# A change to a kernel

A Trainium2 kernel in Tile. Each change is traced through the code before it is run; then its result is given, and at the end why.

## The inputs

From the reference program:

~~~python
D_MODEL = 1024
BATCH = 1
SEQ = 256
DEPTH = 1
GRID_W = 64
D_MIX = D_MODEL
HEAD_DIM = 64
N_Q_HEADS = 8
N_KV_HEADS = 2
GQA_GROUP = N_Q_HEADS // N_KV_HEADS
ATTN_W = N_Q_HEADS * HEAD_DIM
KV_W = N_KV_HEADS * HEAD_DIM
LRU_W = D_MIX - ATTN_W
LRU_BLOCKS = 8
LRU_BW = LRU_W // LRU_BLOCKS
LRU_C = 8.0
CONV_W = 4
CONV_PAD_L = 2
ROPE_THETA = 10000.0
ROPE_HALF = HEAD_DIM // 2
Q_BLOCK = 128
N_EXPERTS = 32
TOP_K = 4
D_FF = D_MODEL
SWIGLU_ALPHA = 1.702
SWIGLU_LIMIT = 7.0
MOE_BLOCK = 256
NORM_EPS = 1e-5
IN_W = ATTN_W + 2 * KV_W + 2 * LRU_W
kernel_name = 'hybrid_attn_rglru_moe_encoder'
_drawn_inputs = setup_inputs
def setup_inputs(seed: int = 0) -> dict:
    key = jax.random.key(seed)
    ks = jax.random.split(key, 32)
    f32 = jnp.float32
    L = DEPTH
    def nrm(k, shape, fan_in):
        return jax.random.normal(k, shape, f32) * (fan_in ** -0.5)
    def gain(k, shape):
        return 1.0 + 0.05 * jax.random.normal(k, shape, f32)
    def bias(k, shape, s=0.01):
        return s * jax.random.normal(k, shape, f32)
    u = jax.random.uniform(ks[10], (L, 2, LRU_W), f32, minval=0.9, maxval=0.999)
    sgm = u ** (1.0 / LRU_C)
    lru_lam = jnp.log(sgm) - jnp.log1p(-sgm)
    return {
        'x': jax.random.normal(ks[0], (BATCH, SEQ, D_MODEL), f32),
        'norm1_g': gain(ks[1], (L, D_MODEL)),
        'w_in': nrm(ks[2], (L, D_MODEL, IN_W), D_MODEL),
        'q_norm_g': gain(ks[3], (L, HEAD_DIM)),
        'k_norm_g': gain(ks[4], (L, HEAD_DIM)),
        'conv_w': nrm(ks[5], (L, CONV_W, LRU_W), CONV_W),
        'conv_b': bias(ks[6], (L, LRU_W)),
        'lru_wa': nrm(ks[7], (L, 2, LRU_BLOCKS, LRU_BW, LRU_BW), LRU_BW),
        'lru_ba': bias(ks[8], (L, 2, LRU_W), 0.1),
        'lru_wi': nrm(ks[9], (L, 2, LRU_BLOCKS, LRU_BW, LRU_BW), LRU_BW),
        'lru_bi': bias(ks[11], (L, 2, LRU_W), 0.1),
        'lru_lam': lru_lam,
        'attn_out_g': gain(ks[12], (L, ATTN_W)),
        'lru_out_g': gain(ks[13], (L, LRU_W)),
        'w_out': nrm(ks[14], (L, D_MIX, D_MODEL), D_MIX),
        'norm2_g': gain(ks[15], (L, D_MODEL)),
        'w_router': nrm(ks[16], (L, D_MODEL, N_EXPERTS), D_MODEL),
        'b_router': bias(ks[17], (L, N_EXPERTS)),
        'w_gate': nrm(ks[18], (L, N_EXPERTS, D_MODEL, D_FF), D_MODEL),
        'b_gate': bias(ks[19], (L, N_EXPERTS, D_FF)),
        'w_up': nrm(ks[20], (L, N_EXPERTS, D_MODEL, D_FF), D_MODEL),
        'b_up': bias(ks[21], (L, N_EXPERTS, D_FF)),
        'w_down': nrm(ks[22], (L, N_EXPERTS, D_FF, D_MODEL), D_FF),
        'b_down': bias(ks[23], (L, N_EXPERTS, D_MODEL)),
        'final_g': gain(ks[24], (D_MODEL,)),
    }
def setup_inputs(seed=0):
    import zlib
    import numpy as np
    out = dict(_drawn_inputs(seed))
    spreads = {}
    factors = {'b_gate': 8.0, 'b_up': 23.963, 'b_down': 8.0}
    for name, (base, spread) in spreads.items():
        noise = np.random.default_rng([zlib.crc32(name.encode()), seed]).standard_normal(out[name].shape)
        drawn = base * np.exp(spread * noise) if base else spread * noise
        out[name] = __import__('jax').numpy.asarray(drawn.astype(out[name].dtype))
    for name, factor in factors.items():
        out[name] = (out[name] * factor).astype(out[name].dtype)
    return out
~~~

## The kernel

This version passes the check below.

~~~python
import math
from contextlib import ExitStack
import numpy as np
import concourse.bass as bass
import concourse.tile as tile
from concourse import mybir
from concourse.masks import make_identity
F32 = mybir.dt.float32
BF = mybir.dt.bfloat16
I32 = mybir.dt.int32
AF = mybir.ActivationFunctionType
OP = mybir.AluOpType
AX = mybir.AxisListType
PSUM = bass.MemoryType.PSUM
ET = mybir.EngineType
D = 1024
T = 256
NT = T // 128
KC = D // 128
NH = 8
NKV = 2
HD = 64
LW = 512
LC = LW // 128
E = 32
TOPK = 4
FF = 1024
IN_W = 1792
GRID_W = 64
RING = 19
LIMIT = 7.0
ALPHA = 1.702
def rope_table():
    m = HD // 4
    inv = np.float32(10000.0) ** (-np.arange(m, dtype=np.float32) / np.float32(m))
    tok = np.arange(T)
    pos = np.stack([tok // GRID_W, tok % GRID_W], 1).astype(np.float32)
    ang = (pos[:, :, None] * inv[None, None, :].astype(np.float32)).astype(np.float32)
    cs = np.stack([np.cos(ang), np.sin(ang)], 1).astype(np.float32)
    return np.ascontiguousarray(np.repeat(cs[:, :, :, None, :], 2, axis=3).reshape(T, 2, HD))
def bc(ap, shape):
    return ap.to_broadcast(shape)
def body(ctx, tc, A, out):
    nc = tc.nc
    V, S, G, PE = nc.vector, nc.scalar, nc.gpsimd, nc.tensor
    ring = ctx.enter_context(tc.tile_pool(name="ring", bufs=RING))
    cst = ctx.enter_context(tc.tile_pool(name="cst", bufs=1))
    ctx.enter_context(tc.manual_schedule())
    def slot(shape, dt=F32):
        return ring.tile(shape, dt, name="w", tag="w")
    x1 = slot([128, NT, D])
    x_d = A["x"][0].rearrange("(t p) d -> p t d", p=128)
    for t in range(NT):
        nc.sync.dma_start(x1[:, t, :], x_d[:, t, :])
    w_in_d = A["w_in"][0].rearrange("(k p) n -> p k n", p=128)
    wi = {}
    for i in (3, 4, 0, 1, 2, 5, 6):
        wi[i] = slot([128, KC, 256])
        nc.sync.dma_start(wi[i], w_in_d[:, :, i * 256:(i + 1) * 256])
    rows = [("conv_w", 16), ("conv_b", 4), ("lru_ba", 8), ("lru_bi", 8), ("lru_lam", 8),
            ("norm2_g", 8), ("attn_out_g", 4), ("lru_out_g", 4)]
    n1row = cst.tile([KC, 128], F32, name="n1row")
    nc.scalar.dma_start(n1row, A["norm1_g"][0].rearrange("(n p) -> n p", p=128))
    n1 = cst.tile([128, KC], F32, name="n1")
    prow = cst.tile([128, 128], F32, name="prow")
    G.memset(prow, 0.0)
    off = {}
    r0 = 0
    for nm, n in rows:
        a = A[nm][0]
        src = a.rearrange("(n p) -> n p", p=128) if len(a.shape) == 1 else a.rearrange("j (n p) -> (j n) p", p=128)
        nc.scalar.dma_start(prow[r0:r0 + n, :], src)
        off[nm] = r0
        r0 += n
    wr = cst.tile([128, KC, E], F32, name="wr")
    br = cst.tile([128, E], F32, name="br")
    xn2 = cst.tile([128, NT, D], F32, name="xn2")
    b3 = cst.tile([96, 2, FF], BF, name="b3")
    ident = cst.tile([128, 128], F32, name="ident")
    make_identity(nc, ident)
    magic = cst.tile([128, 20], I32, name="magic")
    V.memset(magic, 0x5F3759DF)
    ones = cst.tile([128, 128], F32, name="ones")
    V.memset(ones, 1.0)
    upper = cst.tile([128, 128], F32, name="upper")
    iota = cst.tile([128, 4, 64], F32, name="iota")
    emask = cst.tile([96, E], BF, name="emask")
    e4 = cst.tile([128, E], F32, name="e4")
    def late_constants():
        G.memset(upper, 1.0)
        G.affine_select(out=upper, in_=upper, pattern=[[1, 128]], compare_op=OP.is_gt, fill=0.0,
                        base=0, channel_multiplier=-1)
        G.iota(iota, pattern=[[1, 256]], base=1, channel_multiplier=0, allow_small_or_imprecise_dtypes=True)
        G.tensor_tensor(e4, ident[:, 0:32], ident[:, 32:64], OP.add)
        G.tensor_tensor(e4, e4, ident[:, 64:96], OP.add)
        G.tensor_copy(emask, e4[0:96])
        G.tensor_tensor(e4, e4, ident[:, 96:128], OP.add)
        nc.gpsimd.dma_start(wr, A["w_router"][0].rearrange("(k p) e -> p k e", p=128))
        nc.gpsimd.dma_start(br, A["b_router"].to_broadcast([128, E]))
    pos = cst.tile([128, NT, E], F32, name="pos")
    gates = cst.tile([128, NT, E], F32, name="gates")
    cnti = cst.tile([1, E], I32, name="cnti")
    prm = cst.tile([128, 128], F32, name="prm")
    def pcol(nm, i=0):
        return prm[:, off[nm] + i: off[nm] + i + 1]
    def pcols(nm, n, i=0):
        return prm[:, off[nm] + i: off[nm] + i + n]
    def rsqrt(pool, ss, n, scale, eps):
        v = pool.tile([128, n], F32, name=f"rs_v{n}")
        y = pool.tile([128, n], F32, name=f"rs_y{n}", bufs=4 if n < 20 else 1)
        q = pool.tile([128, n], F32, name=f"rs_q{n}")
        V.tensor_scalar(v, ss, scale, eps, op0=OP.mult, op1=OP.add)
        yi = y.bitcast(I32)
        V.tensor_scalar(yi, v.bitcast(I32), 1, None, op0=OP.logical_shift_right)
        V.tensor_tensor(yi, magic[:, :n], yi, OP.subtract)
        for _ in range(3):
            V.tensor_tensor(q, y, y, OP.mult)
            V.scalar_tensor_tensor(q, q, -0.5, v, op0=OP.mult, op1=OP.mult)
            V.scalar_tensor_tensor(y, q, 1.5, y, op0=OP.add, op1=OP.mult)
        return y
    w_out_d = A["w_out"][0].rearrange("(c k p) n -> c p k n", k=2, p=128)
    srcs = [A[n][0].rearrange("e (c k p) n -> e c p k n", k=2, p=128) for n in ("w_gate", "w_up", "w_down")]
    plan = [("o", 0, c) for c in (2, 3, 0, 1)] + [(m, e, c) for e in range(E) for m in range(3) for c in range(4)]
    loaded = {}
    def prefetch(n):
        for _ in range(n):
            m, e, c = plan.pop(0)
            s = slot([128, 2, D])
            nc.sync.dma_start(s, w_out_d[c] if m == "o" else srcs[m][e, c])
            loaded[m, e, c] = s
    def weights(m, e):
        while (m, e, 3) not in loaded:
            prefetch(1)
        return [loaded.pop((m, e, c)) for c in range(4)]
    gs = cst.tile([128, NT, 1], F32, name="gs")
    g = locals()
    front(tc, A, g)
    experts(tc, A, out, g)
def front(tc, A, g):
    nc = tc.nc
    V, S, G, PE = nc.vector, nc.scalar, nc.gpsimd, nc.tensor
    cst, slot, x1, wi = g["cst"], g["slot"], g["x1"], g["wi"]
    ident, ones, prm, prow = g["ident"], g["ones"], g["prm"], g["prow"]
    pcol, pcols, off, rsqrt = g["pcol"], g["pcols"], g["off"], g["rsqrt"]
    prefetch, weights = g["prefetch"], g["weights"]
    xn2, wr, br, b3 = g["xn2"], g["wr"], g["br"], g["b3"]
    n1 = g["n1"]
    pos, gates, cnti, upper, e4 = g["pos"], g["gates"], g["cnti"], g["upper"], g["e4"]
    with ExitStack() as ctx:
        fr = ctx.enter_context(tc.tile_pool(name="fr", bufs=1))
        pp = ctx.enter_context(tc.tile_pool(name="pf", bufs=8, space=PSUM))
        def ps(shape, dt=F32):
            return pp.tile(shape, dt, name="ps", tag="ps")
        wg = fr.tile([128, 2, 2, LC, 64], F32, name="wg")
        for kd_, nm in enumerate(("lru_wa", "lru_wi")):
            nc.gpsimd.dma_start(wg[:, kd_], A[nm][0].rearrange("d (c n) i j -> (n i) d c j", n=2))
        rope = fr.tile([128, NT, 2, HD], F32, name="rope")
        nc.gpsimd.dma_start(rope, A["rope"].rearrange("(t p) c d -> p t c d", p=128))
        qkg = fr.tile([128, 2, HD], F32, name="qkg")
        nc.gpsimd.dma_start(qkg[:, 0, :], A["q_norm_g"].to_broadcast([128, HD]))
        nc.gpsimd.dma_start(qkg[:, 1, :], A["k_norm_g"].to_broadcast([128, HD]))
        ss1 = fr.tile([128, NT], F32, name="ss1")
        xT = slot([128, KC, T])
        for t in range(NT):
            S.activation(xn2[:, t, :], x1[:, t, :], AF.Square, accum_out=ss1[:, t:t + 1])
        def x_trans(t):
            r = []
            for kg in range(2):
                p = ps([128, 4, 128])
                for k in range(4):
                    kk = kg * 4 + k
                    PE.transpose(p[:, k, :], x1[:, t, kk * 128:(kk + 1) * 128], ident)
                r.append(p)
            return r
        px = x_trans(0)
        pt = ps([128, KC])
        PE.transpose(pt, g["n1row"], ident[0:KC, 0:KC])
        V.tensor_copy(n1, pt)
        px += x_trans(1)
        for i, p in enumerate(px):
            t, kg = i // 2, i % 2
            V.tensor_tensor(xT[:, kg * 4:kg * 4 + 4, t * 128:(t + 1) * 128], p,
                            bc(n1[:, kg * 4:kg * 4 + 4, None], [128, 4, 128]), OP.mult)
        rstd1 = rsqrt(fr, ss1, NT, 1.0 / D, 1e-5)
        rbc = fr.tile([128, T], F32, name="rbc")
        bl = slot([32, 2, FF])
        nc.gpsimd.dma_start(bl[:, 0, :], A["b_gate"][0])
        nc.gpsimd.dma_start(bl[:, 1, :], A["b_up"][0])
        prefetch(4)
        xu = fr.tile([128, LC, 260], F32, name="xu")
        xc = fr.tile([128, LC, T], F32, name="xc")
        G.memset(xu, 0.0)
        g["late_constants"]()
        def proj_channel(i, h):
            p = ps([128, T])
            for k in range(KC):
                PE.matmul(p, lhsT=wi[i][:, k, h * 128:(h + 1) * 128], rhs=xT[:, k, :],
                          start=k == 0, stop=k == KC - 1)
            return p
        for c in range(LC):
            p = proj_channel(3 + c // 2, c % 2)
            if c == 0:
                pt = ps([128, 128])
                PE.transpose(pt, prow, ident)
                V.tensor_copy(prm, pt)
                pb = ps([128, NT, 128])
                for t in range(NT):
                    PE.matmul(pb[:, t, :], lhsT=bc(rstd1[:, t:t + 1], [128, 128]), rhs=ident, start=True, stop=True)
                S.activation(rbc, pb.rearrange("p a b -> p (a b)"), AF.Copy)
            V.tensor_tensor(xu[:, c, 2:2 + T], p, rbc, OP.mult)
            S.activation(xc[:, c, :], xu[:, c, 0:T], AF.Identity, scale=pcol("conv_w", c),
                         bias=pcol("conv_b", c))
            for j in range(1, 4):
                V.scalar_tensor_tensor(xc[:, c, :], xu[:, c, j:j + T], pcol("conv_w", j * LC + c),
                                       xc[:, c, :], op0=OP.mult, op1=OP.add)
        lam = pcols("lru_lam", 8)
        cc = fr.tile([128, 8], F32, name="cc")
        cch = fr.tile([128, 8], F32, name="cch")
        e1 = fr.tile([128, 8], F32, name="e1")
        e2 = fr.tile([128, 8], F32, name="e2")
        e3 = fr.tile([128, 8], F32, name="e3")
        S.activation(e1, lam, AF.Abs)
        S.activation(e1, e1, AF.Exp, scale=-1.0)
        V.tensor_scalar(e2, e1, 2.0, None, op0=OP.add)
        V.reciprocal(e2, e2)
        V.tensor_tensor(e1, e1, e2, OP.mult)
        V.tensor_tensor(e2, e1, e1, OP.mult)
        V.tensor_scalar(e3, e2, 1.0 / 17, 1.0 / 15, op0=OP.mult, op1=OP.add)
        for n in (13, 11, 9, 7, 5, 3, 1):
            V.tensor_tensor(e3, e3, e2, OP.mult)
            V.tensor_scalar(e3, e3, 1.0 / n, None, op0=OP.add)
        V.scalar_tensor_tensor(e3, e3, -8.0, e1, op0=OP.mult, op1=OP.mult)
        V.tensor_scalar(e2, lam, 0.0, 4.0, op0=OP.min, op1=OP.mult)
        V.tensor_tensor(cc, e3, e2, OP.add)
        V.tensor_scalar(cch, cc, 0.5, None, op0=OP.mult)
        hb = fr.tile([128, 16], F32, name="hb")
        V.tensor_scalar(hb, pcols("lru_ba", 16), 0.5, None, op0=OP.mult)
        tq = fr.tile([128, NT, 2, HD], F32, name="tq")
        G.tensor_scalar(qkg[:, 0, :], qkg[:, 0, :], HD ** -0.5, None, op0=OP.mult)
        for t in range(NT):
            G.tensor_tensor(tq[:, t], rope[:, t], bc(qkg[:, 0:1, :], [128, 2, HD]), OP.mult)
            G.tensor_tensor(rope[:, t], rope[:, t], bc(qkg[:, 1:2, :], [128, 2, HD]), OP.mult)
        tk = rope
        b2 = fr.tile([32, 2, FF], BF, name="b2")
        G.tensor_copy(b3[0:32], bl)
        G.tensor_tensor(bl, bl, b3[0:32], OP.subtract)
        G.tensor_copy(b2, bl)
        G.tensor_tensor(bl, bl, b2, OP.subtract)
        G.tensor_copy(b3[32:64], b2)
        G.tensor_copy(b3[64:96], bl)
        hq = slot([128, NT, 768])
        rr = slot([128, 3, 640])
        def proj_token(i):
            p = ps([128, NT, 256])
            for t in range(NT):
                for k in range(KC):
                    PE.matmul(p[:, t, :], lhsT=xT[:, k, t * 128:(t + 1) * 128], rhs=wi[i][:, k, :],
                              start=k == 0, stop=k == KC - 1)
            return p
        def evac_token(i, p):
            for t in range(NT):
                S.activation(hq[:, t, i * 256:(i + 1) * 256], p[:, t, :], AF.Copy, scale=rstd1[:, t:t + 1])
        def head_ss(lo, n, dst):
            for t in range(NT):
                S.activation(rr[:, 0, t * 256:t * 256 + n * HD], hq[:, t, lo:lo + n * HD], AF.Square)
                V.tensor_reduce(dst[:, t], rr[:, 0, t * 256:t * 256 + n * HD].rearrange("p (h d) -> p h d", d=HD),
                                axis=AX.X, op=OP.add)
        evac_token(2, proj_token(2))
        ssk = fr.tile([128, NT, NKV], F32, name="ssk")
        ssq = fr.tile([128, NT, NH], F32, name="ssq")
        kd = fr.tile([128, NT, NKV, 2, HD], F32, name="kd")
        head_ss(512, NKV, ssk)
        rk = rsqrt(fr, ssk.rearrange("p a b -> p (a b)"), NT * NKV, 1.0 / HD, 1e-6)
        for t in range(NT):
            kh = hq[:, t, 512:640].rearrange("p (h d) -> p h d", d=HD)
            V.tensor_tensor(kh, kh, bc(rk[:, t * 2:t * 2 + 2, None], [128, 2, HD]), OP.mult)
            a, b = rr[:, 1, 0:128], rr[:, 2, 0:128]
            for x_, u in ((a, 0), (b, 1)):
                V.tensor_tensor(x_.rearrange("p (h d) -> p h d", d=HD), kh, bc(tk[:, t, u:u + 1, :], [128, 2, HD]),
                                OP.mult)
            a4 = a.rearrange("p (h a f i) -> p h a f i", h=2, f=2, i=16)
            b4 = b.rearrange("p (h a f i) -> p h a f i", h=2, f=2, i=16)
            for u in range(2):
                o4 = kd[:, t, :, u].rearrange("p h (a f i) -> p h a f i", f=2, i=16)
                V.tensor_tensor(o4[..., 0, :], a4[..., 0, :], b4[..., 1, :], OP.subtract)
                V.tensor_tensor(o4[..., 1, :], a4[..., 1, :], b4[..., 0, :], OP.add)
        TH = slot([128, 2, LC, T])
        TI = slot([128, 2, LC, T])
        AA = slot([128, 2, LC, T])
        for c in range(LC):
            for d in range(2):
                p = ps([128, 2, T])
                for kd_ in range(2):
                    for n in range(2):
                        sl = slice(n * 64, n * 64 + 64)
                        PE.matmul(p[sl, kd_, :], lhsT=wg[sl, kd_, d, c, :], rhs=xc[sl, c, :], start=True, stop=True)
                j = d * LC + c
                S.activation(TH[:, d, c, :], p[:, 0, :], AF.Tanh, scale=0.5, bias=hb[:, j:j + 1])
                S.activation(TI[:, d, c, :], p[:, 1, :], AF.Tanh, scale=0.5, bias=hb[:, 8 + j:9 + j])
                S.activation(AA[:, d, c, :], TH[:, d, c, :], AF.Exp, scale=cc[:, j:j + 1], bias=cc[:, j:j + 1])
                S.activation(TH[:, d, c, :], TH[:, d, c, :], AF.Tanh, scale=cch[:, j:j + 1], bias=cch[:, j:j + 1])
        S.activation(TH, TH, AF.Sqrt, scale=-1.0)
        for d in range(2):
            V.scalar_tensor_tensor(TI[:, d], TI[:, d], 1.0, xc, op0=OP.add, op1=OP.mult)
        def rope_q(i):
            lo = i * 256
            for t in range(NT):
                src = hq[:, t, lo:lo + 256].rearrange("p (h d) -> p h d", d=HD)
                a, b = rr[:, 1, 0:256], rr[:, 2, 0:256]
                for x_, u in ((a, 0), (b, 1)):
                    V.tensor_tensor(x_.rearrange("p (h d) -> p h d", d=HD), src,
                                    bc(tq[:, t, u:u + 1, :], [128, 4, HD]), OP.mult)
                a4 = a.rearrange("p (g f i) -> p g f i", f=2, i=16)
                b4 = b.rearrange("p (g f i) -> p g f i", f=2, i=16)
                o4 = hq[:, t, lo:lo + 256].rearrange("p (g f i) -> p g f i", f=2, i=16)
                V.tensor_tensor(o4[:, :, 0, :], a4[:, :, 0, :], b4[:, :, 1, :], OP.subtract)
                V.tensor_tensor(o4[:, :, 1, :], a4[:, :, 1, :], b4[:, :, 0, :], OP.add)
        for i in range(2):
            evac_token(i, proj_token(i))
            head_ss(i * 256, 4, ssq[:, :, i * 4:i * 4 + 4])
            rope_q(i)
        rq = rsqrt(fr, ssq.rearrange("p a b -> p (a b)"), NT * NH, 1.0 / HD, 1e-6)
        prefetch(2)
        gg = slot([128, 2, LC, T])
        gx, gt = gg[:, 0], gg[:, 1]
        def gate_proj(h):
            cs = slice(2 * h, 2 * h + 2)
            for c in range(2 * h, 2 * h + 2):
                p = proj_channel(5 + h, c % 2)
                V.tensor_tensor(gx[:, c, :], p, rbc, OP.mult)
            S.activation(gt[:, cs], gx[:, cs], AF.Square)
            V.tensor_scalar(gt[:, cs], gt[:, cs], 0.044715, 1.0, op0=OP.mult, op1=OP.add)
            V.tensor_tensor(gt[:, cs], gt[:, cs], gx[:, cs], OP.mult)
            S.activation(gt[:, cs], gt[:, cs], AF.Tanh, scale=math.sqrt(2.0 / math.pi))
        qT = fr.tile([128, 4, T], F32, name="qT")
        kT = fr.tile([128, NKV, T], F32, name="kT")
        def k_trans():
            p = ps([128, NKV, NT, 128])
            for v in range(NKV):
                for t in range(NT):
                    PE.transpose(p[:, v, t, :], kd[:, t, v].rearrange("p u d -> p (u d)"), ident)
            S.activation(kT.rearrange("p a b -> p (a b)"), p.rearrange("p v a b -> p (v a b)"), AF.Copy)
        def q_trans(t):
            p = ps([128, 4, 128])
            for j in range(4):
                PE.transpose(p[:, j, :], hq[:, t, j * 128:(j + 1) * 128], ident)
            S.activation(qT[:, :, t * 128:(t + 1) * 128], p, AF.Copy)
        at = fr.tile([128, LC, 128], F32, name="at")
        mx = fr.tile([128, NT, 8], F32, name="mx")
        sm = fr.tile([128, NT, 8], F32, name="sm")
        ssa = fr.tile([128, NT], F32, name="ssa")
        mT = slot([128, KC, T])
        pso = {}
        def scores(t, v):
            pv = [ps([128, 2, T]) for _ in range(2)]
            for jj in range(2):
                for u in range(2):
                    sl = slice(u * 64, u * 64 + 64)
                    PE.matmul(pv[u][:, jj, :], lhsT=qT[sl, 2 * v + jj, t * 128:(t + 1) * 128],
                              rhs=kT[sl, v, :], start=True, stop=True)
            for u in range(2):
                V.tensor_reduce(mx[:, t, 4 * v + u:4 * v + u + 3:2], pv[u], axis=AX.X, op=OP.max)
            hs = slice(4 * v, 4 * v + 4)
            f = rq[:, t * 8 + 4 * v:t * 8 + 4 * v + 4]
            V.scalar_tensor_tensor(mx[:, t, hs], mx[:, t, hs], -1.0, f, op0=OP.mult, op1=OP.mult)
            pb = slot([128, 2, 4, T])
            for h in range(4):
                hh = 4 * v + h
                S.activation(pb[:, 0, h, :], pv[h % 2][:, h // 2, :], AF.Exp, scale=f[:, h:h + 1],
                             bias=mx[:, t, hh:hh + 1], accum_out=sm[:, t, hh:hh + 1])
            return pb
        def normalize(t, v, pb):
            hs = slice(4 * v, 4 * v + 4)
            V.reciprocal(sm[:, t, hs], sm[:, t, hs])
            for h in range(4):
                V.tensor_scalar(pb[:, 0, h, :], pb[:, 0, h, :], sm[:, t, 4 * v + h:4 * v + h + 1], None, op0=OP.mult)
        def p_trans(pb):
            pr = pb[:, 0]
            pT = pb[:, 1].rearrange("p h (kc q) -> p h kc q", kc=2)
            for hh in range(2):
                p = ps([128, 2, 2, 128])
                for h2 in range(2):
                    for kc in range(2):
                        PE.transpose(p[:, h2, kc, :], pr[:, hh * 2 + h2, kc * 128:(kc + 1) * 128], ident)
                if hh == 0:
                    V.tensor_copy(pT[:, 0:2], p)
                else:
                    S.activation(pT[:, 2:4], p, AF.Copy)
        def attend(t, v, pb):
            if t not in pso:
                pso[t] = ps([128, 4, 128])
            po = pso[t]
            pT = pb[:, 1].rearrange("p h (kc q) -> p h kc q", kc=2)
            for c in range(2):
                for kc in range(2):
                    for h2 in range(2):
                        PE.matmul(po[h2 * 64:h2 * 64 + 64, 2 * v + c, :],
                                  lhsT=hq[:, kc, 640 + v * 64:640 + v * 64 + 64],
                                  rhs=pT[:, c * 2 + h2, kc, :], start=kc == 0, stop=kc == 1)
        def attend_end(t):
            po = pso[t]
            V.tensor_tensor(mT[:, 0:4, t * 128:(t + 1) * 128], po,
                            bc(pcols("attn_out_g", 4)[:, :, None], [128, 4, 128]), OP.mult)
            S.activation(at, po, AF.Square)
            at1 = fr.tile([128, 128], F32, name="at1")
            V.tensor_reduce(at1, at.rearrange("p c q -> p q c"), axis=AX.X, op=OP.add)
            return at1
        def attend_ss(t, at1):
            p = ps([128, 1])
            PE.matmul(p, lhsT=at1, rhs=ones[:, 0:1], start=True, stop=True)
            V.tensor_copy(ssa[:, t:t + 1], p)
        k_trans()
        gate_proj(0)
        q_trans(0)
        pb00 = scores(0, 0)
        pb01 = scores(0, 1)
        q_trans(1)
        gate_proj(1)
        normalize(0, 0, pb00)
        normalize(0, 1, pb01)
        for d in range(2):
            V.scalar_tensor_tensor(TH[:, d], AA[:, d], 1.0, TH[:, d], op0=OP.add, op1=OP.mult)
            V.tensor_tensor(TI[:, d], TI[:, d], TH[:, d], OP.mult)
        p_trans(pb00)
        p_trans(pb01)
        for c in range(LC):
            V.tensor_tensor_scan(TH[:, 0, c, :], AA[:, 0, c, :], TI[:, 0, c, :], 0.0, op0=OP.mult, op1=OP.add)
            V.tensor_tensor_scan(TH[:, 1, c, ::-1], AA[:, 1, c, ::-1], TI[:, 1, c, ::-1], 0.0,
                                 op0=OP.mult, op1=OP.add)
        attend(0, 0, pb00)
        attend(0, 1, pb01)
        pb10 = scores(1, 0)
        pb11 = scores(1, 1)
        V.tensor_tensor(TH[:, 0], TH[:, 0], TH[:, 1], OP.add)
        V.scalar_tensor_tensor(gx, gt, 1.0, gx, op0=OP.add, op1=OP.mult)
        V.scalar_tensor_tensor(gx, TH[:, 0], 0.25, gx, op0=OP.mult, op1=OP.mult)
        for c in range(LC):
            S.activation(mT[:, LC + c, :], gx[:, c, :], AF.Copy, scale=pcol("lru_out_g", c))
        S.activation(gt, gx, AF.Square)
        normalize(1, 0, pb10)
        normalize(1, 1, pb11)
        at0 = attend_end(0)
        gs1 = fr.tile([128, T], F32, name="gs1")
        V.tensor_reduce(gs1, gt.rearrange("p c q -> p q c"), axis=AX.X, op=OP.add)
        wo = weights("o", 0)
        ssl = fr.tile([128, NT], F32, name="ssl")
        def out_proj(half, t, d):
            p = ps([128, 512])
            for k in range(4):
                kk = half * 4 + k
                PE.matmul(p, lhsT=mT[:, kk, t * 128:(t + 1) * 128],
                          rhs=wo[kk // 2][:, kk % 2, d * 512:(d + 1) * 512], start=k == 0, stop=k == 3)
            return p
        def out_add(p, rs, t, d):
            xs = x1[:, t, d * 512:(d + 1) * 512]
            V.scalar_tensor_tensor(xs, p, rs[:, t:t + 1], xs, op0=OP.mult, op1=OP.add)
        pl0 = [out_proj(1, 0, d) for d in range(2)]
        pl_ = ps([128, NT])
        for t in range(NT):
            PE.matmul(pl_[:, t:t + 1], lhsT=gs1[:, t * 128:(t + 1) * 128], rhs=ones[:, 0:1], start=True, stop=True)
        V.tensor_copy(ssl, pl_)
        rml = rsqrt(fr, ssl, NT, 1.0 / LW, 1e-5)
        for d in range(2):
            out_add(pl0[d], rml, 0, d)
        attend_ss(0, at0)
        p_trans(pb10)
        p_trans(pb11)
        p = out_proj(1, 1, 0)
        out_add(p, rml, 1, 0)
        attend(1, 0, pb10)
        attend(1, 1, pb11)
        at1 = attend_end(1)
        p = out_proj(1, 1, 1)
        out_add(p, rml, 1, 1)
        attend_ss(1, at1)
        rma = rsqrt(fr, ssa, NT, 1.0 / LW, 1e-5)
        ss2 = fr.tile([128, NT, 2], F32, name="ss2")
        x2T = slot([128, KC, T])
        rstd2 = [None, None]
        def x2_sq(t, d):
            S.activation(xn2[:, t, d * 512:(d + 1) * 512], x1[:, t, d * 512:(d + 1) * 512], AF.Square,
                         accum_out=ss2[:, t, d:d + 1])
        def x2_trans(t, kg):
            p = ps([128, 4, 128])
            for k in range(4):
                kk = kg * 4 + k
                PE.transpose(p[:, k, :], x1[:, t, kk * 128:(kk + 1) * 128], ident)
            return p
        def x2_evac(p, t, kg):
            V.tensor_tensor(x2T[:, kg * 4:kg * 4 + 4, t * 128:(t + 1) * 128], p,
                            bc(pcols("norm2_g", 4, kg * 4)[:, :, None], [128, 4, 128]), OP.mult)
        def x2_rstd(t):
            V.tensor_tensor(ss2[:, t, 0:1], ss2[:, t, 0:1], ss2[:, t, 1:2], OP.add)
            rstd2[t] = rsqrt(fr, ss2[:, t, 0:1], 1, 1.0 / D, 1e-5)
        pa = {}
        for t in range(NT):
            for d in range(2):
                p = out_proj(0, t, d)
                out_add(p, rma, t, d)
                x2_sq(t, d)
                if t == 1 and d == 0:
                    for kg in range(2):
                        x2_evac(x2_trans(0, kg), 0, kg)
                    x2_rstd(0)
                    S.activation(xn2[:, 0, :], x1[:, 0, :], AF.Copy, scale=rstd2[0])
                if t == 1:
                    pa[d] = x2_trans(1, d) if d == 0 else None
        pa[1] = x2_trans(1, 1)
        x2_evac(pa[0], 1, 0)
        for k in range(4):
            S.activation(x2T[:, 4 + k, 128:256], pa[1][:, k, :], AF.Copy, scale=pcol("norm2_g", 4 + k))
        x2_rstd(1)
        plt = ps([128, T])
        for kk in range(2):
            for q in range(4):
                k = kk * 4 + q
                PE.matmul(plt[q * 32:(q + 1) * 32, :], lhsT=wr[:, k, :], rhs=x2T[:, k, :],
                          start=kk == 0, stop=kk == 1)
        lgT = fr.tile([128, T], F32, name="lgT")
        S.activation(lgT, plt, AF.Copy)
        pl = ps([128, NT, E])
        for t in range(NT):
            PE.matmul(pl[:, t, :], lhsT=lgT[:, t * 128:(t + 1) * 128], rhs=e4, start=True, stop=True)
        S.activation(xn2[:, 1, :], x1[:, 1, :], AF.Copy, scale=rstd2[1])
        lg = fr.tile([128, NT, E], F32, name="lg")
        m8 = fr.tile([128, NT, 8], F32, name="m8")
        for t in range(NT):
            V.scalar_tensor_tensor(lg[:, t], pl[:, t], rstd2[t], br, op0=OP.mult, op1=OP.add)
            V.max(out=m8[:, t], in_=lg[:, t])
        sel = fr.tile([128, NT, E], F32, name="sel")
        eq = fr.tile([128, NT, E], F32, name="eq")
        pre = fr.tile([128, NT, E], F32, name="pre")
        need = fr.tile([128, NT, 1], F32, name="need")
        thr = bc(m8[:, :, TOPK - 1:TOPK], [128, NT, E])
        V.tensor_tensor(sel, lg, thr, OP.is_gt)
        V.tensor_tensor(eq, lg, thr, OP.is_equal)
        V.tensor_reduce(need, sel, axis=AX.X, op=OP.add)
        for t in range(NT):
            V.tensor_tensor_scan(pre[:, t], ones[:, 0:E], eq[:, t], 0.0, op0=OP.mult, op1=OP.add)
        V.tensor_tensor(pre, pre, bc(need, [128, NT, E]), OP.add)
        V.scalar_tensor_tensor(eq, pre, float(TOPK), eq, op0=OP.is_le, op1=OP.mult)
        V.tensor_tensor(sel, sel, eq, OP.add)
        pk = ps([128, NT, E])
        PE.matmul(pk[:, 0], lhsT=upper, rhs=sel[:, 0], start=True, stop=True)
        PE.matmul(pk[:, 1], lhsT=ones, rhs=sel[:, 0], start=True, stop=False)
        PE.matmul(pk[:, 1], lhsT=upper, rhs=sel[:, 1], start=False, stop=True)
        pc = ps([1, E])
        for t in range(NT):
            PE.matmul(pc, lhsT=ones[:, 0:1], rhs=sel[:, t], start=t == 0, stop=t == NT - 1)
        V.scalar_tensor_tensor(pos, pk, 1.0, sel, op0=OP.add, op1=OP.mult)
        V.tensor_copy(cnti, pc)
        nm = fr.tile([128, NT, 1], F32, name="nm")
        G.tensor_scalar(nm, m8[:, :, 0:1], -1.0, None, op0=OP.mult)
        for t in range(NT):
            S.activation(gates[:, t], lg[:, t], AF.Exp, bias=nm[:, t, :])
        G.tensor_tensor(gates, gates, sel, OP.mult)
def experts(tc, A, out, g):
    nc = tc.nc
    V, S, G, PE = nc.vector, nc.scalar, nc.gpsimd, nc.tensor
    slot, x1, xn2, pos, gates = g["slot"], g["x1"], g["xn2"], g["pos"], g["gates"]
    ident, ones, iota, emask, b3, cnti = g["ident"], g["ones"], g["iota"], g["emask"], g["b3"], g["cnti"]
    pcols, rsqrt, weights = g["pcols"], g["rsqrt"], g["weights"]
    with ExitStack() as ctx:
        wk = ctx.enter_context(tc.tile_pool(name="wk", bufs=1))
        pa = ctx.enter_context(tc.tile_pool(name="pa", bufs=1, space=PSUM))
        pp = ctx.enter_context(tc.tile_pool(name="pe", bufs=4, space=PSUM))
        def ps(shape):
            return pp.tile(shape, F32, name="pse", tag="pse")
        acc = [[pa.tile([128, 512], F32, name=f"acc{t}{d}") for d in range(2)] for t in range(NT)]
        xo = [wk.tile([128, KC, 64], F32, name=f"xo{b}") for b in range(3)]
        go = [wk.tile([128, 512], F32, name=f"go{b}") for b in range(3)]
        gTo = wk.tile([128, NT, 128], F32, name="gTo")
        Y = [wk.tile([128, 512], F32, name=f"Y{d}") for d in range(2)]
        n2 = bc(pcols("norm2_g", KC).rearrange("p (h c) -> p c h", h=2)[:, :, :, None], [128, 4, 2, 64])
        def select(e, b):
            sl = wk.tile([128, NT, 64], F32, name="sl", bufs=2)
            V.tensor_tensor(sl, bc(iota[:, b:b + 1, :], [128, NT, 64]),
                            bc(pos[:, :, e:e + 1], [128, NT, 64]), OP.is_equal)
            return sl
        def gather(sl, dst):
            p = ps([128, 512])
            for t in range(NT):
                for h in range(2):
                    PE.matmul(p[h * 64:h * 64 + 64, :], lhsT=sl[:, t, :], rhs=xn2[:, t, h * 512:(h + 1) * 512],
                              start=t == 0, stop=t == NT - 1)
            xr = wk.tile([128, 512], F32, name="xr")
            S.activation(xr, p, AF.Copy)
            p = ps([128, 4, 2, 64])
            for c in range(4):
                PE.transpose(p[:, c].rearrange("p a b -> p (a b)"), xr[:, c * 128:(c + 1) * 128], ident)
            V.tensor_tensor(dst.rearrange("p (h c) s -> p c h s", h=2), p, n2, OP.mult)
        def ffn1(w, xT, e, which):
            p = ps([128, 512])
            for h in range(2):
                PE.matmul(p[h * 64:h * 64 + 64, :], lhsT=bc(emask[:, e:e + 1], [96, 64]),
                          rhs=b3[:, which, h * 512:(h + 1) * 512], start=True, stop=False)
            for k in range(KC):
                for h in range(2):
                    PE.matmul(p[h * 64:h * 64 + 64, :], lhsT=xT[:, k, :],
                              rhs=w[k // 2][:, k % 2, h * 512:(h + 1) * 512], start=False, stop=k == KC - 1)
            return p
        def act_gate(p, gp):
            sg = wk.tile([128, 512], F32, name="sg")
            V.tensor_scalar(gp, p, LIMIT, None, op0=OP.min)
            S.activation(sg, gp, AF.Sigmoid, scale=ALPHA)
            V.tensor_tensor(gp, gp, sg, OP.mult)
        def act_up(p, gp):
            u = wk.tile([128, 512], F32, name="sg")
            V.tensor_scalar(u, p, LIMIT, -LIMIT, op0=OP.min, op1=OP.max)
            V.scalar_tensor_tensor(gp, u, 1.0, gp, op0=OP.add, op1=OP.mult)
        def h_trans(h, hT):
            p = ps([128, 4, 128])
            for c in range(4):
                PE.transpose(p[:, c, :], h[:, c * 128:(c + 1) * 128], ident)
            S.activation(hT, p.rearrange("p a b -> p (a b)"), AF.Copy)
        def ffn2(w, hT, flip):
            p = ps([128, 512])
            for j in range(KC):
                hf, c = j // 4, j % 4
                for q in range(2):
                    d = q ^ flip
                    PE.matmul(p[q * 64:q * 64 + 64, :], lhsT=hT[:, c * 128 + hf * 64:c * 128 + hf * 64 + 64],
                              rhs=w[j // 2][:, j % 2, d * 512:(d + 1) * 512], start=j == 0, stop=j == KC - 1)
            return p
        def overflow(cnt, fn, b=1):
            with tc.If(cnt > 64 * b, preferred_fallthrough_block=False):
                fn(b)
                if b < 3:
                    overflow(cnt, fn, b + 1)
        def prepare(e, then=None):
            sl = select(e, 0)
            if then:
                then()
            xT = wk.tile([128, KC, 64], F32, name="xT", bufs=2)
            gather(sl, xT)
            if e % 2 == 0:
                gd = wk.tile([128, NT, 2, 2, 64], F32, name="gd")
                st["gd"] = gd
            gd = st["gd"]
            for d in range(2):
                G.tensor_tensor(gd[:, :, d, (e % 2) ^ d, :], sl, bc(gates[:, :, e:e + 1], [128, NT, 64]), OP.mult)
            return xT
        def pair_weights():
            gd = st["gd"]
            p = ps([128, NT, 2, 128])
            for t in range(NT):
                for d in range(2):
                    PE.transpose(p[:, t, d, :], gd[:, t, d].rearrange("p a b -> p (a b)"), ident)
            gT = wk.tile([128, NT, 2, 128], F32, name="gT")
            S.activation(gT, p, AF.Copy)
            return gT
        def open_acc():
            for t in range(NT):
                for d in range(2):
                    PE.matmul(acc[t][d], lhsT=ident, rhs=x1[:, t, d * 512:(d + 1) * 512], start=True, stop=False)
        def add_b_down():
            bd = slot([E, D])
            nc.gpsimd.dma_start(bd, A["b_down"][0])
            gts = wk.tile([E, NT, 128], F32, name="gts")
            p = ps([E, NT, 128])
            for t in range(NT):
                PE.transpose(p[:, t, :], gates[:, t, :], ident)
            V.tensor_copy(gts, p)
            for t in range(NT):
                for d in range(2):
                    PE.matmul(acc[t][d], lhsT=gts[:, t, :], rhs=bd[:, d * 512:(d + 1) * 512], start=False, stop=False)
        st = {}
        gs = g["gs"]
        def gate_norm():
            V.tensor_reduce(gs, gates, axis=AX.X, op=OP.add)
            V.reciprocal(gs, gs)
            V.tensor_tensor(gates, gates, bc(gs, [128, NT, E]), OP.mult)
        nxt = prepare(0, gate_norm)
        for e in range(E):
            xT = nxt
            wg, wu, wd = weights(0, e), weights(1, e), weights(2, e)
            cnt = nc.values_load(cnti[:, e:e + 1], engines=(ET.PE, ET.DVE, ET.Activation), min_val=0, max_val=T)
            gp = wk.tile([128, 512], F32, name="gp")
            act_gate(ffn1(wg, xT, e, 0), gp)
            act_up(ffn1(wu, xT, e, 1), gp)
            if e % 2 == 1:
                gT = pair_weights()
            if e + 1 < E:
                nxt = prepare(e + 1)
            def ov_in(b):
                gather(select(e, b), xo[b - 1])
                act_gate(ffn1(wg, xo[b - 1], e, 0), go[b - 1])
                act_up(ffn1(wu, xo[b - 1], e, 1), go[b - 1])
                h_trans(go[b - 1], go[b - 1])
            overflow(cnt, ov_in)
            if e == 0:
                open_acc()
            if e == 2:
                add_b_down()
            hT = wk.tile([128, 512], F32, name="hT")
            h_trans(gp, hT)
            py = ffn2(wd, hT, e % 2)
            for q in range(2):
                S.activation(Y[q ^ (e % 2)][q * 64:q * 64 + 64, :], py[q * 64:q * 64 + 64, :], AF.Copy)
            def ov_out(b):
                sl = select(e, b)
                gdo = wk.tile([128, NT, 2, 64], F32, name="gdo")
                for u in range(2):
                    V.tensor_tensor(gdo[:, :, u, :], sl, bc(gates[:, :, e:e + 1], [128, NT, 64]), OP.mult)
                p = ps([128, NT, 128])
                for t in range(NT):
                    PE.transpose(p[:, t, :], gdo[:, t].rearrange("p a b -> p (a b)"), ident)
                S.activation(gTo, p, AF.Copy)
                S.activation(go[b - 1], ffn2(wd, go[b - 1], 0), AF.Copy)
                for t in range(NT):
                    for d in range(2):
                        hs = slice(d * 64, d * 64 + 64)
                        PE.matmul(acc[t][d], lhsT=gTo[hs, t, :], rhs=go[b - 1][hs, :], start=False, stop=False)
            overflow(cnt, ov_out)
            if e % 2 == 1:
                for t in range(NT):
                    for d in range(2):
                        PE.matmul(acc[t][d], lhsT=gT[:, t, d, :], rhs=Y[d], start=False, stop=e == E - 1)
            if e == E - 2:
                fg1 = slot([1, D])
                nc.scalar.dma_start(fg1, A["final_g"].rearrange("(a d) -> a d", a=1))
                fg = slot([128, 2, 512])
                for d in range(2):
                    p = ps([128, 512])
                    PE.matmul(p, lhsT=ones[0:1, :], rhs=fg1[:, d * 512:(d + 1) * 512], start=True, stop=True)
                    V.tensor_copy(fg[:, d, :], p)
        ssf = wk.tile([128, NT, 2], F32, name="ssf")
        o_d = out[0].rearrange("(t p) d -> t p d", p=128)
        for t in range(NT):
            for d in range(2):
                S.activation(xn2[:, t, d * 512:(d + 1) * 512], acc[t][d], AF.Square, accum_out=ssf[:, t, d:d + 1])
            V.tensor_tensor(ssf[:, t, 0:1], ssf[:, t, 0:1], ssf[:, t, 1:2], OP.add)
            rf = rsqrt(wk, ssf[:, t, 0:1], 1, 1.0 / D, 1e-5)
            for d in range(2):
                V.scalar_tensor_tensor(xn2[:, t, d * 512:(d + 1) * 512], acc[t][d], rf, fg[:, d, :],
                                       op0=OP.mult, op1=OP.mult)
            nc.sync.dma_start(o_d[t], xn2[:, t, :])
_INS = ["x", "norm1_g", "w_in", "q_norm_g", "k_norm_g", "conv_w", "conv_b", "lru_wa", "lru_ba", "lru_wi",
        "lru_bi", "lru_lam", "attn_out_g", "lru_out_g", "w_out", "norm2_g", "w_router", "b_router", "w_gate",
        "b_gate", "w_up", "b_up", "w_down", "b_down", "final_g"]
def build(tc, A, out):
    with ExitStack() as ctx:
        body(ctx, tc, A, out)
def kernel(**inputs):
    import concourse.bacc as _bacc
    from concourse.bass_utils import run_bass_kernel_spmd as _run
    nc = _bacc.Bacc("TRN2", target_bir_lowering=False, num_devices=1)
    arrays, A = {}, {}
    src = {n: inputs[n] for n in _INS}
    src["rope"] = rope_table()
    for name, a in src.items():
        a = np.ascontiguousarray(a)
        arrays[f"in_{name}_dram"] = a
        A[name] = nc.dram_tensor(f"in_{name}_dram", a.shape, mybir.dt.from_np(a.dtype), kind="ExternalInput").ap()
    out = nc.dram_tensor("out_0_dram", (1, T, D), F32, kind="ExternalOutput").ap()
    with tile.TileContext(nc) as tc:
        build(tc, A, out)
    r = _run(nc, [arrays], core_ids=[0])
    return r.results[0]["out_0_dram"]
~~~

## The check

Each version is built for the chip and then run in the instruction-level simulator with its race detector on. The run must end, and the outputs must be finite and agree with the reference within bounds. A version can fail by a data race, a semaphore race, a deadlock, NaN or inf, wrong values, a read of memory that it has not written, or a refusal by the build. The simulator fills memory that was never written with NaN and refuses most reads of bytes that still belong to an earlier tile. Tile gives a tile its slot at its first write; tiles of one tag take their slots in the order in which the code first writes them, while other ready work may be reordered; a deadlock over slots is found when the kernel is built. The race detector takes semaphore waits and drains, with what follows from them, as order. Queue order serves between TensorE's matmuls and transposes, except in the row-tile case below; on another engine it does not order a compute instruction's write after an earlier compute instruction's read, whatever the distance. It also counts as data races, when nothing orders them, two engines on one PSUM bank and 32-partition quadrant, reads included; two matmuls from different row tiles of one tiling mode into one bank and quadrant; and two Pool instructions in which different Q7 cores both read or both write the same 16 partitions, the cores being counted from each operand's start partition. A wait on an engine's compute instruction covers its earlier compute instructions. Most reads of SBUF or PSUM bytes last written under another tensor's name are refused, padding included.

## Change 1, to the kernel above

~~~diff
--- before.py
+++ after.py
@@ -577,7 +577,7 @@
             V.tensor_tensor(sl, bc(iota[:, b:b + 1, :], [128, NT, 64]),
                             bc(pos[:, :, e:e + 1], [128, NT, 64]), OP.is_equal)
             return sl
-        def gather(sl, dst):
+        def gather(sl):
             p = ps([128, 512])
             for t in range(NT):
                 for h in range(2):
@@ -585,6 +585,8 @@
                               start=t == 0, stop=t == NT - 1)
             xr = wk.tile([128, 512], F32, name="xr")
             S.activation(xr, p, AF.Copy)
+            return xr
+        def gather_trans(xr, dst):
             p = ps([128, 4, 2, 64])
             for c in range(4):
                 PE.transpose(p[:, c].rearrange("p a b -> p (a b)"), xr[:, c * 128:(c + 1) * 128], ident)
@@ -627,19 +629,11 @@
                 fn(b)
                 if b < 3:
                     overflow(cnt, fn, b + 1)
-        def prepare(e, then=None):
-            sl = select(e, 0)
-            if then:
-                then()
-            xT = wk.tile([128, KC, 64], F32, name="xT", bufs=2)
-            gather(sl, xT)
+        def combine(e, sl):
             if e % 2 == 0:
-                gd = wk.tile([128, NT, 2, 2, 64], F32, name="gd")
-                st["gd"] = gd
-            gd = st["gd"]
+                st["gd"] = wk.tile([128, NT, 2, 2, 64], F32, name="gd")
             for d in range(2):
-                G.tensor_tensor(gd[:, :, d, (e % 2) ^ d, :], sl, bc(gates[:, :, e:e + 1], [128, NT, 64]), OP.mult)
-            return xT
+                G.tensor_tensor(st["gd"][:, :, d, (e % 2) ^ d, :], sl, bc(gates[:, :, e:e + 1], [128, NT, 64]), OP.mult)
         def pair_weights():
             gd = st["gd"]
             p = ps([128, NT, 2, 128])
@@ -654,9 +648,9 @@
                 for d in range(2):
                     PE.matmul(acc[t][d], lhsT=ident, rhs=x1[:, t, d * 512:(d + 1) * 512], start=True, stop=False)
         def add_b_down():
-            bd = slot([E, D])
+            bs = slot([E, D + T])
+            bd, gts = bs[:, 0:D], bs[:, D:].rearrange("p (t q) -> p t q", t=NT)
             nc.gpsimd.dma_start(bd, A["b_down"][0])
-            gts = wk.tile([E, NT, 128], F32, name="gts")
             p = ps([E, NT, 128])
             for t in range(NT):
                 PE.transpose(p[:, t, :], gates[:, t, :], ident)
@@ -670,34 +664,22 @@
             V.tensor_reduce(gs, gates, axis=AX.X, op=OP.add)
             V.reciprocal(gs, gs)
             V.tensor_tensor(gates, gates, bc(gs, [128, NT, E]), OP.mult)
-        nxt = prepare(0, gate_norm)
-        for e in range(E):
-            xT = nxt
-            wg, wu, wd = weights(0, e), weights(1, e), weights(2, e)
-            cnt = nc.values_load(cnti[:, e:e + 1], engines=(ET.PE, ET.DVE, ET.Activation), min_val=0, max_val=T)
-            gp = wk.tile([128, 512], F32, name="gp")
-            act_gate(ffn1(wg, xT, e, 0), gp)
-            act_up(ffn1(wu, xT, e, 1), gp)
-            if e % 2 == 1:
-                gT = pair_weights()
-            if e + 1 < E:
-                nxt = prepare(e + 1)
-            def ov_in(b):
-                gather(select(e, b), xo[b - 1])
+        def pair_scatter(gT, last):
+            for t in range(NT):
+                for d in range(2):
+                    PE.matmul(acc[t][d], lhsT=gT[:, t, d, :], rhs=Y[d], start=False, stop=last)
+        def ov_gate(e, wg):
+            def fn(b):
+                gather_trans(gather(select(e, b)), xo[b - 1])
                 act_gate(ffn1(wg, xo[b - 1], e, 0), go[b - 1])
+            return fn
+        def ov_up(e, wu):
+            def fn(b):
                 act_up(ffn1(wu, xo[b - 1], e, 1), go[b - 1])
                 h_trans(go[b - 1], go[b - 1])
-            overflow(cnt, ov_in)
-            if e == 0:
-                open_acc()
-            if e == 2:
-                add_b_down()
-            hT = wk.tile([128, 512], F32, name="hT")
-            h_trans(gp, hT)
-            py = ffn2(wd, hT, e % 2)
-            for q in range(2):
-                S.activation(Y[q ^ (e % 2)][q * 64:q * 64 + 64, :], py[q * 64:q * 64 + 64, :], AF.Copy)
-            def ov_out(b):
+            return fn
+        def ov_out(e, wd):
+            def fn(b):
                 sl = select(e, b)
                 gdo = wk.tile([128, NT, 2, 64], F32, name="gdo")
                 for u in range(2):
@@ -711,11 +693,53 @@
                     for d in range(2):
                         hs = slice(d * 64, d * 64 + 64)
                         PE.matmul(acc[t][d], lhsT=gTo[hs, t, :], rhs=go[b - 1][hs, :], start=False, stop=False)
-            overflow(cnt, ov_out)
+            return fn
+        sl = select(0, 0)
+        gate_norm()
+        xT = wk.tile([128, KC, 64], F32, name="xT", bufs=2)
+        gather_trans(gather(sl), xT)
+        combine(0, sl)
+        late = None
+        for e in range(E):
+            last = e == E - 1
+            wg, wu, wd = weights(0, e), weights(1, e), weights(2, e)
+            cnt = nc.values_load(cnti[:, e:e + 1], engines=(ET.PE, ET.DVE, ET.Activation), min_val=0, max_val=T)
+            gp = wk.tile([128, 512], F32, name="gp")
+            if not last:
+                sl = select(e + 1, 0)
+            pg = ffn1(wg, xT, e, 0)
+            if late:
+                overflow(*late)
+            act_gate(pg, gp)
+            if e == 0:
+                overflow(cnt, ov_gate(e, wg))
+            act_up(ffn1(wu, xT, e, 1), gp)
+            if not last:
+                xr = gather(sl)
+                combine(e + 1, sl)
+            hT = wk.tile([128, 512], F32, name="hT")
+            h_trans(gp, hT)
+            if not last:
+                xT = wk.tile([128, KC, 64], F32, name="xT", bufs=2)
+                gather_trans(xr, xT)
+            if e == 0:
+                overflow(cnt, ov_up(e, wu))
+                open_acc()
+            else:
+                def ov_in(b, e=e, wg=wg, wu=wu):
+                    ov_gate(e, wg)(b)
+                    ov_up(e, wu)(b)
+                overflow(cnt, ov_in)
             if e % 2 == 1:
-                for t in range(NT):
-                    for d in range(2):
-                        PE.matmul(acc[t][d], lhsT=gT[:, t, d, :], rhs=Y[d], start=False, stop=e == E - 1)
+                gT = pair_weights()
+            elif e > 0:
+                pair_scatter(gT, False)
+            if e == 2:
+                add_b_down()
+            py = ffn2(wd, hT, e % 2)
+            for q in range(2):
+                S.activation(Y[q ^ (e % 2)][q * 64:q * 64 + 64, :], py[q * 64:q * 64 + 64, :], AF.Copy)
+            late = (cnt, ov_out(e, wd))
             if e == E - 2:
                 fg1 = slot([1, D])
                 nc.scalar.dma_start(fg1, A["final_g"].rearrange("(a d) -> a d", a=1))
@@ -724,6 +748,8 @@
                     p = ps([128, 512])
                     PE.matmul(p, lhsT=ones[0:1, :], rhs=fg1[:, d * 512:(d + 1) * 512], start=True, stop=True)
                     V.tensor_copy(fg[:, d, :], p)
+        overflow(*late)
+        pair_scatter(gT, True)
         ssf = wk.tile([128, NT, 2], F32, name="ssf")
         o_d = out[0].rearrange("(t p) d -> t p d", p=128)
         for t in range(NT):
~~~

### Trace

1. The hunks in order.
- `gather` is split: `gather(sl)` returns `xr` (pool `wk`, one buffer); `gather_trans(xr, dst)` does the transposes (tag `pse`) and writes `dst`.
- `prepare` goes; `combine(e, sl)` keeps the Pool writes into `st["gd"]`, and allocates a new `gd` when its argument is even.
- `add_b_down`: `bd` and `gts` become views of one ring slot `[E, D + T]`; the `wk` tile `gts` goes.
- The old loop head goes; `pair_scatter`, `ov_gate`, `ov_up` and `ov_out` become functions returning closures.
- The new loop: `select(e + 1, 0)` early, the previous expert's output overflow through `late`, `combine(e + 1, sl)` before `pair_weights()`, and the scatter moved into the next even iteration.
- After the loop: `overflow(*late)` and `pair_scatter(gT, True)`.

2. Split gather. `xr` is written by ScalarE and read by `gather_trans`. Can another `xr` come between the two? Between them stand `combine`, the `hT` and `xT` allocations and `h_trans`, none of which calls `gather`. The overflow gathers at e=0 (`ov_gate`) precede it, and those in `ov_in` follow `gather_trans(xr, xT)`. One buffer is enough, so this closes.

3. Ring slots. A slot holds 2048 fp32, 8192 bytes per partition. The new `bs` needs (1024 + 256) * 4 = 5120 bytes, so it fits. Its two views are disjoint: the DMA fills columns 0 to 1023, and `V.tensor_copy(gts, p)` fills 1024 to 1279. Both are written before the matmuls read them.
Does deferring `wd` exhaust 19 slots? At the head of e=1, the live tiles are 12 new weights plus four `wd` of expert 0, 16 in all; `x1` ended its ring use at `open_acc()` in e=0. At e=31 they are 12 + 4 + `fg` and at most `fg1`, 18 in all. The releases of `wg` and `wu` of expert e-1 lie in the previous iteration. Slots cannot be strictly rotated, because `x1`, the first allocation, outlives the twentieth allocation in the passing front. No slot cycle arises.

4. Tag `sl`, two buffers. `sl` for e+1 is held through `overflow(*late)`. Each `select(e, b)` inside takes the other buffer, and its readers (the `gdo` multiplications) precede the next level's select. One held plus one transient is two. It closes.

5. Tag `pse`, four banks. `pg` is held over `late`, while the late body holds one transpose bank, then one `ffn2` bank. At e=0, `ov_gate` runs after `act_gate(pg, gp)`, the last reader of `pg`. Four accumulators plus four `pse` banks make eight, as before.

6. `gp`, `hT`, `xT`. `gp` of e is first written after `late`; the previous one was last read in `h_trans`. `hT` is read by `ffn2` before the next write in the following iteration. `xT` for e+1 is written after both `ffn1` calls on the old one and has two buffers. These close.

7. The combine weights: which tile does `pair_weights()` read? Its first line is `gd = st["gd"]`, evaluated when called. By hand:
- Before the loop, `combine(0, sl)` allocates gd0 and writes `[:, :, 0, 0, :]` and `[:, :, 1, 1, :]`.
- e=0: `combine(1, sl)` has an odd argument, so there is no new tile; it writes `[:, :, 0, 1, :]` and `[:, :, 1, 0, :]`. gd0 is now complete for experts 0 and 1. `pair_weights()` is not called, since `e % 2 == 1` is false.
- e=1: `last` is false, so `combine(2, sl)` runs after the up projection. Argument 2 is even, so `st["gd"] = wk.tile([128, NT, 2, 2, 64], F32, name="gd")` makes gd2 the current tile. It writes (d=0, u=0) and (d=1, u=1) only.
- Still e=1, later: `gT = pair_weights()`. It fetches gd2, not gd0.
In the old code `pair_weights()` stood before `prepare(e + 1)`, so it fetched gd0.

8. What does that call read? `PE.transpose(p[:, t, d, :], gd[:, t, d].rearrange("p a b -> p (a b)"), ident)` reads both u halves, 128 columns, for each t and d. In gd2, for d=0, columns u=1 (64 to 127) are unwritten; for d=1, u=0 is unwritten. They would be filled by `combine(3, sl)`, which runs in iteration e=2, later in the code.
Could that later write be scheduled first? The read is traced first, so the dependency with the later write is write-after-read; it cannot supply these bytes.
The default is one buffer for `gd`, the pool being opened with `bufs=1`. gd0's accessors are only Pool writes, so its slot is handed to gd2 without a deadlock. The unwritten halves hold bytes last written under gd0, and the check refuses most such reads. No `If` surrounds the call, so it does not depend on the token counts.

9. Does the suspicion extend to other trips? A middle trip, e=15: `combine(16, sl)` replaces the tile before `pair_weights()`, the same fault. At e=31 `last` is true, no combine runs, and the tile allocated at e=29 for experts 30 and 31 is complete, so only the last pair is right.

10. Accumulators and `Y`. `open_acc()` at e=0 starts the groups with `start=True`; the first late `ov_out` adds at e=1. `pair_scatter(gT, False)` at e=2 precedes expert 2's write of `Y`; the final call has `stop=True`. The order of the additions is sound. The full-bank `start=True` covers all 128 partitions, consistent with the zero region that the Trainium skill's PSUM page gives.

11. Overflow at e=0. `ov_gate` fills `xo` and `go` under the count test, and `ov_up` reads them under the same test with the same `cnt`. Each level that reads has therefore been written. `late` carries the `cnt` and `wd` of its own expert as arguments, so late binding does not mix them. Nothing in iteration 0 fails.

12. Weighing. The slots, banks and closures hold. The certain fault, on every schedule, is at e=1: `combine(2, sl)` rebinds `st["gd"]` before `pair_weights()`, whose transposes read halves of the new tile that nothing has written and whose slot still holds gd0's data. Wrong combine weights for pair 0 and 1 would follow, if the check does not refuse the read first. The forecast is an unwritten or stale-tile read.

Verdict before the run: it reads memory that it has not written, or goes out of bounds (chance of passing: 2 in 100).

### Result

The version deadlocked.

~~~text
DeadlockException: Deadlock detected!
Tile sl_1092 (needed by I-1091, BassTileConditionalBlock from kernel.py::628) is waiting for a slot of tag 'sl' (without tag= or offset=, a tile's tag is its name) of pool 'wk' (bufs=2); only 1 of that tag's slots is held (by sl_1066), but this control-flow block can't start until as many are free as its body uses.
Tile w_1375 (needed by I-1376, InstDMACopy from kernel.py::129) is waiting for a slot of tag 'w' (without tag= or offset=, a tile's tag is its name) of pool 'ring' (bufs=19); all of that tag's slots are held by w_1033, w_1035, w_1037, w_1039, w_1041, w_1043, w_1045, w_1047, w_1049, w_1051, w_1363, w_1365, w_1367, w_1369, w_1371, w_1373, w_519, w_521, w_63.
If the tiles on a line above must be live at the same time, raise bufs= for their tag or give some of them another tag.
  line 782, in kernel: with tile.TileContext(nc) as tc:
~~~

## Trying a fix

The message names two waits. On the first, sl_1092 belongs to the block of line 628 in `overflow`; sl_1066 holds one of two slots. The change's early `sl = select(e + 1, 0)` keeps its tile past e=0's `ov_gate`, whose three levels select again, so the block needs both slots. The ring line follows: `x1`, twelve expert 0 weights and six of expert 1 make 19. A repair must keep tiles held over a block out of its tags. A third `sl` buffer may merely be claimed by the three-level body. The same slip holds `pg` in `pse` over `late`, whose body draws six such tiles. Steps 7 and 8 found another fault, which the deadlock hides: `pair_weights()` must precede `combine(e + 1, sl)`.

~~~diff
--- before.py
+++ after.py
@@ -564,5 +564,5 @@
         wk = ctx.enter_context(tc.tile_pool(name="wk", bufs=1))
         pa = ctx.enter_context(tc.tile_pool(name="pa", bufs=1, space=PSUM))
-        pp = ctx.enter_context(tc.tile_pool(name="pe", bufs=4, space=PSUM))
+        pp = ctx.enter_context(tc.tile_pool(name="pe", bufs=3, space=PSUM))
         def ps(shape):
             return pp.tile(shape, F32, name="pse", tag="pse")
@@ -574,5 +574,5 @@
         n2 = bc(pcols("norm2_g", KC).rearrange("p (h c) -> p c h", h=2)[:, :, :, None], [128, 4, 2, 64])
         def select(e, b):
-            sl = wk.tile([128, NT, 64], F32, name="sl", bufs=2)
+            sl = wk.tile([128, NT, 64], F32, name="sl" if b else "sn", bufs=2)
             V.tensor_tensor(sl, bc(iota[:, b:b + 1, :], [128, NT, 64]),
                             bc(pos[:, :, e:e + 1], [128, NT, 64]), OP.is_equal)
@@ -592,6 +592,6 @@
                 PE.transpose(p[:, c].rearrange("p a b -> p (a b)"), xr[:, c * 128:(c + 1) * 128], ident)
             V.tensor_tensor(dst.rearrange("p (h c) s -> p c h s", h=2), p, n2, OP.mult)
-        def ffn1(w, xT, e, which):
-            p = ps([128, 512])
+        def ffn1(w, xT, e, which, dst=None):
+            p = ps([128, 512]) if dst is None else dst
             for h in range(2):
                 PE.matmul(p[h * 64:h * 64 + 64, :], lhsT=bc(emask[:, e:e + 1], [96, 64]),
@@ -708,5 +708,6 @@
             if not last:
                 sl = select(e + 1, 0)
-            pg = ffn1(wg, xT, e, 0)
+            pg = pp.tile([128, 512], F32, name="pg", tag="pg", bufs=1)
+            ffn1(wg, xT, e, 0, pg)
             if late:
                 overflow(*late)
@@ -715,4 +716,6 @@
                 overflow(cnt, ov_gate(e, wg))
             act_up(ffn1(wu, xT, e, 1), gp)
+            if e % 2 == 1:
+                gT = pair_weights()
             if not last:
                 xr = gather(sl)
@@ -731,7 +734,5 @@
                     ov_up(e, wu)(b)
                 overflow(cnt, ov_in)
-            if e % 2 == 1:
-                gT = pair_weights()
-            elif e > 0:
+            if e % 2 == 0 and e > 0:
                 pair_scatter(gT, False)
             if e == 2:
~~~

No block's body draws on a tag with a tile held across it: the early selection sits in `sn`, the gate sums in `pg`. PSUM stays at eight banks, 4 + 3 + 1; the 1024 bytes of `sn` replace those of the removed `gts`. `pair_weights()` now reads a complete `gd`. The risks are three `pse` banks instead of four, and two counts live at once in registers. Both look bearable, so a pass is likely. Chance of passing: 80 in 100.

The patched version passed the check.

The pass confirms that the edits together let the build order every block and the run end correctly; the patched version was not run on a chip. It cures the fault: held tiles and block bodies use different tags, and of the change, only the later place of `pair_weights()` is taken back, and one `pse` bank goes to `pg`. "A repair must keep" is too strong: enough buffers for the held tile and the whole body, a way the message also names, or a last reader before the block, as in the passing kernel, meets the rule too. No run tested the `pg` and `pair_weights()` hunks alone.

## Why change 1 failed

The rule is in the message: a control-flow block cannot start until as many slots of a tag are free as its body uses. A tile of that tag whose last readers are held behind the block, as `manual_schedule` holds the `gather(sl)` matmuls here, keeps its slot until the block has run; where too few other slots are free, each waits on the other. Here the block needed both `sl` slots and one was held. In the passing kernel `prepare(e + 1)` put all readers of the early selection before the overflow blocks, so none was held across them.

On a chip. The build stops while the instructions are being ordered, so no program exists and nothing reaches a chip.

The trace in hindsight. Step 4 went wrong: "One held plus one transient is two." It counted one body select live at a time and assumed that a conditional block claims its slots level by level. The step also looked only at `late`; the first block under a held `sl` is `overflow(cnt, ov_gate(e, wg))` at e=0. The printed nesting, `fn(b)` followed by `overflow(cnt, fn, b + 1)` up to 3, set beside `bufs=2` and a reader after the block, showed the risk.

Step 1 lists `pair_scatter` among the functions returning closures; it returns nothing and issues its matmuls when called. Step 11's "Nothing in iteration 0 fails" is false. So is step 12's "The slots, banks and closures hold", and its forecast of an unwritten or stale-tile read missed the deadlock at expert 0. Step 5 counts the banks of the late body level by level in the same way while `pg` is held. The message does not test that count, so it stays unproved; the patched version gives `pg` its own tag.

The `gd` fault of steps 7 and 8 stands in the failing version's code. It was not met, since the build ended first. The patched version lacks it, because it calls `pair_weights()` before `combine(e + 1, sl)`.

To carry over. When a change holds a rotating tile across a Tile `If` whose body allocates the same tag, count the slots the whole block must find free at its start, beside the held tile. If they are too few, put the held tile's last reader before the block, give the tile another tag, or raise `bufs=` far enough. Do this for every block in the hold, including one that occurs only in the first iteration.
